# A change to a kernel

A Trainium2 kernel in Tile. Each change is traced through the code before it is run; then its result is given, and at the end why.

## The inputs

From the reference program:

~~~python
D_MODEL = 1024
BATCH = 1
SEQ = 512
DEPTH = 2
N_MIXERS = 4
HEAD_DIM = 64
ROPE_THETA = 500000.0
ROT_DIM = HEAD_DIM // 4
Q_BLOCK = 128
A_HEADS = 16
A_KV_HEADS = 4
A_WINDOW = 128
B_HEADS = 16
B_Q_RANK = 384
B_KV_RANK = 256
B_NOPE = 64
B_ROPE = 32
B_V = 64
C_HEADS = 16
C_KV_HEADS = 4
C_CMP_LEN = 32
C_CMP_STRIDE = 16
C_CMP_HIDDEN = 128
C_SEL_LEN = 64
C_N_SEL = 16
C_WINDOW = 512
D_HEADS = 8
D_SUB = 64
M_GROUPS = 4
M_PER_GROUP = 8
M_EXPERTS = M_GROUPS * M_PER_GROUP
M_TOPK = 2
M_HIDDEN = 512
LN_EPS = 1e-5
RMS_EPS = 1e-6
D_MIX = D_MODEL
N_GROUPS = 4
GROUP_WIDTH = D_MIX // N_GROUPS
N_HEADS_GROUP = GROUP_WIDTH // HEAD_DIM
CONF_KERNEL = 31
SHORT_KERNEL = 3
FFN_KERNEL = 3
D_FF = 2816
BLOCK_Q = 128
RET_CHUNK = 128
ROPE_BASE = 10000.0
NORM_EPS = 1e-6
N_IN_SLICES = 12
D_IN = N_IN_SLICES * GROUP_WIDTH
_drawn_inputs = setup_inputs
def setup_inputs(seed=0):
    out = dict(first_inputs(seed))
    for name, value in second_inputs(seed + 1).items():
        if name != "x":
            out[name + "_2"] = value
    return out
def setup_inputs(seed=0):
    import zlib
    import numpy as np
    out = dict(_drawn_inputs(seed))
    spreads = {}
    factors = {'b_q_norm': 7.01, 'b_kv_norm': 3.987, 'conf_dw_b_2': 2.848, 'conf_ln_b_2': 5.999}
    for name, (base, spread) in spreads.items():
        noise = np.random.default_rng([zlib.crc32(name.encode()), seed]).standard_normal(out[name].shape)
        drawn = base * np.exp(spread * noise) if base else spread * noise
        out[name] = jnp.asarray(drawn.astype(out[name].dtype))
    for name, factor in factors.items():
        out[name] = (out[name] * factor).astype(out[name].dtype)
    return out
~~~

## The kernel

This version passes the check below. Parts that the changes do not touch are left out, as marked.

~~~python
import math
from contextlib import ExitStack
import numpy as np
import concourse.bass as bass
import concourse.tile as tile
from concourse import mybir
from concourse.bass import ds
F32 = mybir.dt.float32
F32R = mybir.dt.float32r
BF16 = mybir.dt.bfloat16
I32 = mybir.dt.int32
U32 = mybir.dt.uint32
AF = mybir.ActivationFunctionType
ALU = mybir.AluOpType
AX = mybir.AxisListType.X
PSUM = bass.MemoryType.PSUM
T = 512
D = 1024
NT = 4
BIG = 1.0e30
LOW = -3.0e38
ALPHA = (2 * 2) ** 0.25
LN_EPS = 1e-5
RMS_EPS = 1e-6
NE = 32
CAP = 64
NB = 35
NWT = 17
# ... lines 29 to 35 stand in the diff
    pos = np.arange(T, dtype=f)
    def rope_table(inv):
        ang = (pos[:, None] * inv[None, :].astype(f)).astype(f).astype(np.float64)
        cos, sin = np.cos(ang).astype(f), np.sin(ang).astype(f)
        t = np.stack([np.concatenate([cos, cos], 1), np.concatenate([-sin, sin], 1)], 1)
        n = t.shape[2]
        return np.ascontiguousarray(t.reshape(NT, 128, 2, n).transpose(1, 0, 2, 3).reshape(128, NT * 2 * n))
    def inv_rope(rot):
        half = rot // 2
        return (f(1.0) / np.power(f(500000.0), np.arange(half, dtype=f) * f(2.0 / rot), dtype=f)).astype(f)
    c["t_rope_a"] = rope_table(inv_rope(16))
    c["t_rope_b"] = rope_table(inv_rope(32))
    c["t_rot"] = rope_table(np.power(f(10000.0), -np.arange(0, 64, 2, dtype=f) / f(64), dtype=f))
    i = np.arange(128)
    prev = np.where(i[None, :] > i[:, None], 0.0, -BIG).astype(f)
    tri = np.where(i[None, :] <= i[:, None], 0.0, -BIG).astype(f)
    stri = np.where(i[None, :] < i[:, None], 0.0, -BIG).astype(f)
    c["t_ident"] = np.eye(128, dtype=f)
    c["t_mask_a"] = np.concatenate([prev, tri], 1)
    c["t_mask_b"] = np.concatenate([np.zeros((128, 384), f), tri], 1)
    c["t_mask_s"] = np.concatenate([np.zeros((128, 384), f), stri], 1)
    c["t_upper"] = (i[:, None] < i[None, :]).astype(f)
    c["t_ones"] = np.ones((128, 128), f)
    c["t_iota"] = np.broadcast_to(np.arange(1, CAP + 1, dtype=f), (128, CAP)).copy()
    c["t_desc"] = np.broadcast_to(np.arange(8, 0, -1, dtype=f), (128, 8)).copy()
    c["t_blk"] = (i[:, None] // 64 == i[None, :] // 64).astype(f) / f(64)
    blk2 = np.zeros((128, 2), f)
    blk2[:64, 0] = 1.0 / 64
    blk2[64:, 1] = 1.0 / 64
    c["t_blk2"] = blk2
    x = np.arange(T)[None, :] - i[:, None]
    dec = []
    for h in range(4):
        lg = math.log1p(-2.0 ** (-5.0 - h))
        dec.append(np.where(x >= 0, np.exp(np.maximum(x, 0) * lg) * 0.125, 0.0))
    c["t_decay"] = np.stack(dec).astype(f)
    return c
class XT:
    def __init__(self, b, n):
        self.tiles = []
        self.grow(b, n)
    def grow(self, b, n):
        for i in range(0, n, 2):
            if n - i >= 2:
                self.tiles.append((b.bt([128, 2, T], F32R, "xh"), b.bt([128, 2, T], F32R, "xl")))
            else:
                t = b.bt([128, 2, T], F32R, "xhl")
                self.tiles.append((t[:, 0:1], t[:, 1:2]))
    def pair(self, k):
        return self.tiles[k // 2]
    def __getitem__(self, k):
        h, l = self.tiles[k // 2]
        return h[:, k % 2], l[:, k % 2]
class Build:
    def __init__(self, tc, I, out, ctx):
        self.tc, self.nc, self.I, self.out = tc, tc.nc, I, out
        nc = self.nc
        pool = lambda n, **k: ctx.enter_context(tc.tile_pool(name=n, bufs=1, **k))
        self.cst = pool("cst")
        self.bigp = pool("bigp")
        self.wtp = pool("wtp")
        self.smp = pool("smp")
        self.rt = pool("rt")
        self.psp = pool("psp", space=PSUM)
        ctx.enter_context(tc.manual_schedule())
        self.live = self.stream = self.n = 0
        self.queue, self.ready, self.taken = [], [], []
        self.prep_as = PREP["a"]
        self.h = [self.cst.tile([128, D], F32, name=f"h{c}") for c in range(NT)]
# ... lines 105 to 111 stand in the diff
            setattr(self, n, self.const("t_" + n, [128, w]))
        self.ident16 = self.cst.tile([128, 128], BF16, name="ident16")
        self.nc.vector.tensor_copy(self.ident16, self.ident)
    def const(self, name, shape):
        t = self.cst.tile(shape, F32, name=name)
        self.nc.sync.dma_start(t, self.I[name])
        return t
    def nm(self, p):
        self.n += 1
        return f"{p}{self.n}"
    def bt(self, shape, dt=F32, name="b"):
        self.live += 1
        assert self.live <= NB, "big slots"
        return self.bigp.tile(shape, dt, name=self.nm(name), tag="big", bufs=NB)
    def free(self, n=1):
        self.live -= n
        assert self.live >= 0
        self.pump()
    def wt(self, shape, dt=F32, name="w"):
        return self.wtp.tile(shape, dt, name=self.nm(name), tag="wt", bufs=NWT)
    def sm(self, cols, name="s"):
        if cols <= 16:
            return self.smp.tile([128, cols], F32, name=self.nm(name), tag="sm", bufs=40)
        return self.smp.tile([128, cols], F32, name=self.nm(name), tag="sml", bufs=8)
    def ps(self, shape, name="p", dt=F32):
        return self.psp.tile(shape, dt, name=self.nm(name), tag="ps", bufs=8)
    def push(self, specs, cap):
        self.queue.extend((sp, cap) for sp in specs)
        self.pump()
    def recap(self, cap):
        self.queue = [(sp, cap) for sp, _ in self.queue]
        self.pump()
    def pump(self):
        while self.queue:
            (parts, shape, split), cap = self.queue[0]
            cost = 2 if split else 1
            if self.live + cost + split > NB or self.stream + cost > cap:
                return
            self.queue.pop(0)
            self.live += cost
            self.stream += cost
            st = self.bigp.tile(shape, F32, name=self.nm("st"), tag="big", bufs=NB)
            for dst, src in parts:
                self.nc.sync.dma_start(dst(st), src)
            self.ready.append([st, split, cost, 0])
    def split(self, e, eng=None):
        nc = self.nc
        st, _, _, _ = e
        shape = list(st.shape)
        hi = self.bigp.tile(shape, F32R, name=self.nm("hi"), tag="big", bufs=NB)
        lo = self.bigp.tile(shape, F32R, name=self.nm("lo"), tag="big", bufs=NB)
        nc.scalar.activation(hi, st, AF.Copy)
        (eng or nc.gpsimd).tensor_tensor(out=lo, in0=st, in1=hi.bitcast(F32), op=ALU.subtract)
        e[0], e[1] = (hi, lo), False
    def part(self, name):
        self.prep_as = PREP[name]
        self.recap(self.prep_as[3])
    def prep(self, n=None, age=None, look=None):
        d = self.prep_as
        n, age, look = (d[i] if x is None else x for i, x in enumerate((n, age, look)))
        for e in self.ready[:look]:
            if n and e[1] and e[3] >= age:
                self.split(e)
                n -= 1
            e[3] += 1
    def take(self):
        assert self.ready, (self.live, self.stream)
        if self.ready[0][1]:
            self.split(self.ready[0], self.nc.vector)
        t, _, cost, _ = self.ready.pop(0)
        self.taken.append(cost)
        return t
    def done(self):
        n = sum(self.taken)
        self.taken = []
        self.stream -= n
        self.free(n)
    def spec(self, ap, k0, nk, c0, n):
        src = ap[k0 * 128:(k0 + nk) * 128, c0:c0 + n].rearrange("(k p) c -> p k c", p=128)
        return ([(lambda t: t, src)], [128, nk, n], True)
    def spec_tm(self, ap, c0, n=512, ks=None):
        ks = list(range(ap.shape[0] // 128)) if ks is None else ks
        return [self.spec(ap, ks[i], min(2, len(ks) - i), c0, n) for i in range(0, len(ks), 2)]
    def mm3(self, p, ah, al, bh, bl, first, last):
        nc = self.nc
        nc.tensor.matmul(p, ah, bh, start=first, stop=False)
        nc.tensor.matmul(p, ah, bl, start=False, stop=False)
        nc.tensor.matmul(p, al, bh, start=False, stop=last)
    def tm_block(self, xT, order, consume, n=512, lag=None, late=False, hooks={}):
        ws = []
        while len(ws) < len(order):
            hi, lo = self.take()
            ws += [(hi[:, j], lo[:, j]) for j in range(hi.shape[1])]
        for t in range(NT):
            s = slice(t * 128, (t + 1) * 128)
            if lag == 0:
                self.flush(t)
            p = self.ps([128, 512])[:, :n]
            for i, k in enumerate(order):
                (xh, xl), (wh, wl) = xT[k], ws[i]
# ... lines 212 to 217 stand in the diff
                self.done()
            if not late:
                self.prep()
            consume(t, p)
            if late:
                self.prep(1)
            yield
    def tm_block_k(self, xT, order, consume, n=512):
        pp = [self.ps([128, 512])[:, :n] for _ in range(NT)]
        for i, k in enumerate(order):
            if i % 2 == 0:
                hi, lo = self.take()
            for t in range(NT):
                s = slice(t * 128, (t + 1) * 128)
                self.mm3(pp[t], xT[k][0][:, s], xT[k][1][:, s], hi[:, i % 2], lo[:, i % 2], i == 0, i == len(order) - 1)
            if i % 2 or i == len(order) - 1:
                self.done()
                self.prep()
                if i < len(order) - 1:
                    yield
        for t in range(NT):
            consume(t, pp[t])
        yield
    def fm(self, xT, consume):
        hi, lo = self.take()
        p = self.ps([128, T])
        for k in range(8):
            self.mm3(p, hi[:, k], lo[:, k], xT[k][0], xT[k][1], k == 0, k == 7)
        self.done()
        self.prep()
        consume(p)
    def split_to(self, *parts):
        for hi, _, src in parts:
            self.nc.scalar.activation(hi, src, AF.Copy)
        for hi, lo, src in parts:
            self.nc.vector.tensor_tensor(out=lo, in0=src, in1=hi.bitcast(F32), op=ALU.subtract)
    def rstd(self, var, eps, out=None):
        nc = self.nc
        n = var.shape[1]
        r = self.sm(n)
        nc.gpsimd.tensor_scalar(r, var, eps, None, op0=ALU.add)
        nc.gpsimd.tensor_tensor(r, r, self.mhalf.to_broadcast([128, n]), op=ALU.pow)
        return r
    def brow(self, *vs):
        t = self.bt([128, D], F32, "gb")
        n = 0
        for v in vs:
            w = v.shape[-1]
            self.nc.sync.dma_start(t[:, n:n + w], v.rearrange("(o d) -> o d", o=1).broadcast_to([128, w]))
            n += w
        return t
    def ln_half(self, c, j, st):
        self.nc.vector.bn_stats(st[:, 6 * j:6 * j + 6], self.h[c][:, 512 * j:512 * j + 512])
    def ln_chunk(self, c, gb, between=None, st=None):
        nc = self.nc
        h = self.h[c]
        if st is None:
            st = self.sm(12)
            self.ln_half(c, 0, st)
        self.ln_half(c, 1, st)
        mv = self.sm(2)
        nc.vector.bn_aggr(mv, st)
        r = self.rstd(mv[:, 1:2], LN_EPS)
        nc.vector.scalar_tensor_tensor(h, h, mv[:, 0:1], gb[0], op0=ALU.subtract, op1=ALU.mult)
        if between:
            between()
        for s in (slice(0, 512), slice(512, 1024)):
            nc.vector.scalar_tensor_tensor(h[:, s], h[:, s], r, gb[1][:, s], op0=ALU.mult, op1=ALU.add)
    def rstd2(self, ss, eps):
        nc = self.nc
        r = self.sm(1)
        nc.gpsimd.tensor_tensor(r, ss[:, 0:1], ss[:, 1:2], op=ALU.add)
        nc.gpsimd.tensor_scalar(r, r, 1.0 / D, eps, op0=ALU.mult, op1=ALU.add)
        nc.gpsimd.tensor_tensor(r, r, self.mhalf, op=ALU.pow)
        return r
    def ln_parts(self, c, gb, su):
        nc = self.nc
        h = [self.h[c][:, q * 512:(q + 1) * 512] for q in range(2)]
        nm, v = self.sm(1), self.sm(2)
        nc.vector.tensor_scalar(nm, su[:, 0:1], su[:, 1:2], -1.0 / D, op0=ALU.add, op1=ALU.mult)
        for q in range(2):
            nc.scalar.activation(self.junk, h[q], AF.Square, bias=nm, accum_out=v[:, q:q + 1])
        r = self.rstd2(v, LN_EPS)
        x = [self.wt([128, 512], F32, "lm") for _ in range(2)]
        yield
        for q in range(2):
            nc.vector.scalar_tensor_tensor(x[q], h[q], nm, gb[0][:, q * 512:(q + 1) * 512], op0=ALU.add, op1=ALU.mult)
        yield
        for q in range(2):
            nc.vector.scalar_tensor_tensor(h[q], x[q], r, gb[1][:, q * 512:(q + 1) * 512], op0=ALU.mult, op1=ALU.add)
        yield
    def t_chunk(self, srcs, c):
        nc = self.nc
        if self.xT is None:
            self.xT = XT(self, 8)
        xT = self.xT
        s = slice(c * 128, (c + 1) * 128)
        for j in range(2):
            p = self.ps([128, 4, 128])
            for k in range(4):
                nc.tensor.transpose(p[:, k], srcs[j][:, k * 128:(k + 1) * 128], self.ident)
# ... lines 319 to 324 stand in the diff
    def rope(self, x, tab, nh, half):
        nc = self.nc
        n = nh * half * 2
        tmp = self.sm(n) if n <= 128 else self.wt([128, n], F32, "rp")
        tmp = tmp.rearrange("p (h d) -> p h d", d=2 * half)
        cos = tab[:, 0:1, :].to_broadcast([128, nh, 2 * half])
        s0 = tab[:, 1:2, 0:half].to_broadcast([128, nh, half])
        s1 = tab[:, 1:2, half:2 * half].to_broadcast([128, nh, half])
        nc.vector.tensor_tensor(out=tmp[:, :, 0:half], in0=x[:, :, half:2 * half], in1=s0, op=ALU.mult)
        nc.vector.tensor_tensor(out=tmp[:, :, half:2 * half], in0=x[:, :, 0:half], in1=s1, op=ALU.mult)
        nc.vector.tensor_tensor(out=x, in0=x, in1=cos, op=ALU.mult)
        nc.vector.tensor_tensor(out=x, in0=x, in1=tmp, op=ALU.add)
    def step(self, n=1):
        for _ in range(n):
            next(self.bg, None)
    def weave(self, *gens):
        gens = list(gens)
        while gens:
            for g in list(gens):
                try:
                    next(g)
                except StopIteration:
                    gens.remove(g)
    def specs_a(self):
        w = self.I["a_w_in"][0]
        s = self.spec_tm(w, 1024) + self.spec_tm(w, 0) + self.spec_tm(w, 512)
        wo = self.I["a_w_o"][0]
        o = []
        for half in range(2):
            for gp in range(2):
                v = wo[gp * 512:(gp + 1) * 512, half * 512:(half + 1) * 512].rearrange("(q f d) c -> q d f c", q=2, f=4)
                for f in (0, 2):
                    o.append(([((lambda t, q=q: t[q * 64:(q + 1) * 64]), v[q][:, f:f + 2]) for q in range(2)], [128, 2, 512], True))
        return s, o
    def layer_a(self):
        nc, I = self.nc, self.I
        s, o = self.specs_a()
        x = I["x"][0]
        self.ident = self.const("t_ident", [128, 128])
        nc.sync.dma_start(self.h[0], x[0:128])
        self.push(s[:1], 20)
        for c in range(1, NT):
            nc.sync.dma_start(self.h[c], x[c * 128:(c + 1) * 128])
        self.push(s[1:4], 20)
        rt = self.sm(128)
        nc.sync.dma_start(rt, I["t_rope_a"])
        rt = rt.rearrange("p (a b c) -> p a b c", a=NT, b=2)
        self.push(s[4:], 16)
        mask = self.wt([128, 256], F32, "mask")
        nc.sync.dma_start(mask, I["t_mask_a"])
        sink = self.sm(16)
        nc.sync.dma_start(sink, I["a_sinks"][0:1].broadcast_to([128, 16]))
        self.push(o, 12)
        xT = self.xT = XT(self, 8)
        kv = [self.bt([128, 2, 512], F32, "kv") for _ in range(2)]
        qq = [[self.bt([128, 2, 512], F32, "q") for _ in range(2)] for _ in range(2)]
        def eat(dst, nh):
            def f(t, p):
                d = dst[t // 2][:, t % 2]
                nc.scalar.copy(d, p)
                self.rope(d[:, :nh * 64].rearrange("p (h d) -> p h d", d=64)[:, :, 0:16], rt[:, t], nh, 8)
            return f
        k8 = list(range(8))
        for c in range(NT):
            self.t_chunk([self.h[c][:, 0:512], self.h[c][:, 512:1024]], c)
            if c in (0, 3):
                self.prep(1, age=0)
        for _ in self.tm_block_k(xT, k8, eat(kv, 4)):
            pass
        self.late_consts()
        q0 = self.tm_block(xT, k8, eat(qq[0], 8))
        next(q0)
        kd = [self.bt([128, 2, 4, 2, 64], F32, "kd") for _ in range(2)]
        for t in range(NT):
            src = kv[t // 2][:, t % 2, 0:256].rearrange("p (g d) -> p g d", d=64)
            for j in range(2):
                nc.gpsimd.tensor_copy(kd[t // 2][:, t % 2, :, j], src)
        kTs = [self.bt([128, 2, T], F32, "kT") for _ in range(2)]
        kT = [kTs[g // 2][:, g % 2] for g in range(4)]
        qT = []
# ... lines 405 to 467 left out
        def N_(u):
            nm, es, sums = st.pop(u)
# ... lines 470 to 479 left out
        def PT_(u):
            PT[u] = []
            nkb = width(u) // 128
            for gi in range(2):
                for kb in range(nkb):
# ... lines 485 to 489 left out
                    PT[u].append(y)
# ... lines 491 to 503 left out
        def O_(u):
            q, b = u // 4, u % 4
            po = out.pop(u)
# ... lines 507 to 545 left out
    def proj_ln(self, oT, gb, side, at, nfree):
        nc = self.nc
        st = [self.sm(12) for _ in range(NT)]
        def eat(half):
            def f(t, p):
                hc = self.h[t][:, half * 512:(half + 1) * 512]
                nc.vector.scalar_tensor_tensor(hc, hc, ALPHA, p, op0=ALU.mult, op1=ALU.add)
                if half:
                    self.ln_chunk(t, gb, st=st[t])
                    self.after(t)
# ... lines 556 to 566 left out
        self.recap(NB)
# ... lines 568 to 570 left out
    def specs_moe(self, l):
        g, u, d = self.I["moe_w_gate"][l], self.I["moe_w_up"][l], self.I["moe_w_down"][l]
        s = []
        for p in range(NE // 2):
            for w in (g, u):
                for k in (0, 2, 4, 6):
                    for e in (2 * p, 2 * p + 1):
                        s.append(([(lambda t: t, w[e].rearrange("(p k) c -> p k c", k=8)[:, k:k + 2])], [128, 2, 512], False))
            for k in range(4):
                for e in (2 * p, 2 * p + 1):
                    s.append(([(lambda t: t, d[e].rearrange("(p k) c -> p k c", k=4)[:, k:k + 1])], [128, 1, 1024], False))
# ... lines 582 to 594 left out
    def moe_x(self, c):
        nc = self.nc
        xs = self.xr[c] = []
        for j in range(2):
# ... lines 599 to 604 left out
            xs.append(x)
    def moe_logits(self, c):
        nc = self.nc
        xs = self.xr.pop(c)
# ... lines 609 to 611 left out
    def moe_route(self, c):
        nc, g = self.nc, self.rg
        pl = self.pl.pop(c)
# ... lines 615 to 707 left out
    def moe_onehot(self, st):
        nc = self.nc
        P = st["P"] = self.wt([128, NT, 2 * CAP], F32R, "P")
# ... lines 711 to 751 left out
    def moe_xT(self, st):
        nc = self.nc
        st["xT"] = []
        for kh in range(2):
# ... lines 756 to 760 left out
            st["xT"].append(x)
# ... lines 762 to 788 left out
    def moe_down(self, st, take):
# ... lines 790 to 799 left out
        for j in range(2):
# ... lines 801 to 803 left out
            st["y"].append((yh, yl))
# ... lines 805 to 895 left out
    def moe_overflow(self, l):
        nc, tc, I = self.nc, self.tc, self.I
        x = self.bigp.tile([128, 1024], F32, name=self.nm("Rx"), tag="big", bufs=NB)
# ... lines 899 to 901 left out
        with tc.If(most > CAP):
            nc.vector.tensor_copy(R, self.R)
            nc.vector.tensor_copy(Wt, self.Wt)
            with tc.For_i(0, (T - 1) // CAP, 1):
                nc.vector.tensor_scalar(R, R, float(-CAP), None, op0=ALU.add)
                with tc.For_i(0, NE // 2, 1) as p:
# ... lines 908 to 918 left out
                    dy = [self.bigp.tile([128, 1024], F32, name=self.nm("dy"), tag="big", bufs=NB) for _ in range(2)]
                    def take():
                        src, shape = next(it)
                        dy.append(dy.pop(0))
# ... lines 923 to 941 left out
    def specs_b(self):
# ... lines 943 to 946 left out
        for i in range(4):
# ... lines 948 to 951 left out
            g.append((parts, [128, 2, 2, 4, 64], True))
        o = self.spec_tm(I["b_w_o"][0], 0) + self.spec_tm(I["b_w_o"][0], 512)
        return a, g, o
    def start_b(self):
# ... lines 956 to 1009 left out
        for t in range(NT):
            rest.append(down(t))
# ... lines 1012 to 1018 left out
    def layer_b(self):
# ... lines 1020 to 1025 left out
        self.prep_as = PREP["b"]
# ... lines 1027 to 1052 left out
        def k_step(u, ws):
            if u % 2 == 0:
                ws.append(self.take())
# ... lines 1056 to 1095 left out
        def T_(u):
            qT[u] = []
            for i in range(2):
# ... lines 1099 to 1104 left out
                qT[u].append(x[:m])
# ... lines 1106 to 1108 left out
        def blocks(big, small, i):
            return [big[:, 896:1024], small[:, 256 * i:256 * i + 256], big[:, 512:896], big[:, 0:512]]
        def S_(u):
# ... lines 1112 to 1115 left out
            for i in range(2):
                big = self.bt([128, D], F32, "P")
                p2, p3 = self.ps([128, 512]), self.ps([128, 512])
                src = [p2[:, 384:512], p1[:, 256 * i:256 * i + 256], p2[:, 0:384], p3]
                dst = blocks(big, small, i)
# ... lines 1121 to 1130 left out
                P[u].append(dst)
# ... lines 1132 to 1147 left out
        def PT_(u):
            PT[u] = self.transpose_causal(P.pop(u))
            self.free(2)
        def PV_(u):
            po = self.causal_pv(PT.pop(u), lambda kb, i: V[u // 2][:, kb, 2 * (u % 2) + i])
# ... lines 1153 to 1187 left out
                yield
                PV_(u)
            self.free(2)
            yield
        gb = [self.brow(I["ln_g"][1, 0]), self.brow(I["ln_b"][1, 0])]
        self.proj_ln(oT, gb, attend(), {6: 2, 7: 1}, 0)
        self.free(8)
    def load_mix_params(self, l):
        I = self.I
        raw = self.wt([128, 256], F32, "raw")
        n = 0
        for name in ("conf_dw_w", "conf_dw_b", "conf_ln_g", "conf_ln_b", "ret_norm_g", "sc_conv_w"):
            v = I[name + "_2"][l]
            v = v if len(v.shape) == 2 else v.rearrange("(r c) -> r c", r=1)
            self.nc.sync.dma_start(raw[n:n + v.shape[0]], v)
            n += v.shape[0]
        self.raw = raw
    def load_ffn_params(self, l):
        raw = self.wt([128, 3, 128], F32, "raw")
        self.nc.sync.dma_start(raw[:44], self.I["ffn_conv_w_2"][l].rearrange("r (n p) -> n r p", p=128))
        self.raw = raw
    def columns(self, n, blocks, tag):
        nc = self.nc
        raw = self.raw if blocks == 3 else self.raw.rearrange("p (m c) -> p m c", m=blocks)
        p = self.ps([128, blocks, n])
        for m in range(blocks):
            nc.tensor.transpose(p[:, m], raw[:n, m], self.ident[:n, :n])
        t = self.rt.tile([128, blocks, n], F32, name=self.nm("cp"), tag=tag, bufs=2)
        nc.vector.tensor_copy(t, p)
        return t
    def spec_fm(self, ap, c0):
        return ([(lambda t: t, ap[:, c0:c0 + 128].rearrange("(k p) c -> p k c", p=128))], [128, 8, 128], True)
    MIX_ORDER = (2, 3, 4, 5, 0, 1, 6, 7)
    def specs_mix(self, l):
        w, wo = self.I["w_in_2"][l], self.I["w_out_2"][l]
        fm = lambda *cs: [self.spec_fm(w, c * 128) for c in cs]
        a = fm(2, 3, 0, 1)
        tm = lambda s: [self.spec(w, k, 4, s * 256, 256) for k in (0, 4)]
        b = fm(4, 6, 5, 7) + tm(4) + tm(5) + tm(6) + tm(7) + fm(20, 21, 22, 23, 16, 17, 18, 19)
        o = self.spec_tm(wo, 0, ks=self.MIX_ORDER) + self.spec_tm(wo, 512, ks=self.MIX_ORDER)
        return a, b, o
    def pre_start(self, c):
        nc = self.nc
        x = [self.wt([128, 512], F32, "xn") for _ in range(2)]
        ss = self.sm(2)
        hs = [self.h[c][:, q * 512:(q + 1) * 512] for q in range(2)]
        for q in range(2):
            nc.scalar.activation(self.junk, hs[q], AF.Square, accum_out=ss[:, q:q + 1])
        def parts():
            r = self.rstd2(ss, RMS_EPS)
            yield
            for q in range(2):
                nc.vector.scalar_tensor_tensor(x[q], hs[q], r, self.gp[:, q * 512:(q + 1) * 512], op0=ALU.mult, op1=ALU.mult)
            if c == NT - 1:
                self.free(1)
            self.later(c, lambda: self.t_chunk(x, c))
        self.pre_q = parts()
    def pre_finish(self, n=2):
        for _ in range(n):
            next(self.pre_q, None)
    def post_half(self, g, src, c, ss):
        nc = self.nc
        sg = self.wt([128, 512], F32, "sg")
        nc.scalar.activation(self.junk, src, AF.Square, accum_out=ss[:, 0:1])
        nc.vector.tensor_tensor(out=sg, in0=src, in1=g[:, 0:512], op=ALU.mult)
        return sg
    def post_norm(self, g, src, c, ss, sg):
        nc = self.nc
        x = self.wt([128, 512], F32, "pn")
        nc.scalar.activation(self.junk, src, AF.Square, accum_out=ss[:, 1:2])
        nc.vector.tensor_tensor(out=x, in0=src, in1=g[:, 512:1024], op=ALU.mult)
        nc.vector.tensor_scalar(ss[:, 2:3], ss[:, 0:1], ss[:, 1:2], 1.0 / D, op0=ALU.add, op1=ALU.mult)
        r = self.rstd(ss[:, 2:3], RMS_EPS)
        self.pre_finish(1)
        for s, y in ((slice(0, 512), sg), (slice(512, 1024), x)):
            nc.vector.scalar_tensor_tensor(self.h[c][:, s], y, r, self.h[c][:, s], op0=ALU.mult, op1=ALU.add)
    def fm_split(self, n, consume):
        ws = [self.take() for _ in range(n)]
        pp = [self.ps([128, T]) for _ in range(n)]
        for s in (slice(0, 256), slice(256, 512)):
# ... lines 1268 to 1275 stand in the diff
                    if i == n - 1:
                        self.done()
                    self.prep()
                    consume(i, p)
    def rope_to(self, dst, src, tab, nh, half):
        nc = self.nc
        n = nh * half * 2
        tmp = self.wt([128, n], F32, "rp").rearrange("p (h d) -> p h d", d=2 * half)
        nc.vector.tensor_tensor(out=tmp[:, :, 0:half], in0=src[:, :, half:2 * half], in1=tab[:, 1:2, 0:half].to_broadcast([128, nh, half]), op=ALU.mult)
        nc.vector.tensor_tensor(out=tmp[:, :, half:2 * half], in0=src[:, :, 0:half], in1=tab[:, 1:2, half:2 * half].to_broadcast([128, nh, half]), op=ALU.mult)
        nc.vector.tensor_tensor(out=dst, in0=src, in1=tab[:, 0:1, :].to_broadcast([128, nh, 2 * half]), op=ALU.mult)
        nc.gpsimd.tensor_tensor(out=dst, in0=dst, in1=tmp, op=ALU.add)
    def mix(self, l):
        nc, I = self.nc, self.I
        mask = self.wt([128, 512], F32, "smask")
        nc.sync.dma_start(mask, I["t_mask_s"])
        rot = self.wt([128, NT, 2, 64], F32, "rot")
        nc.sync.dma_start(rot.rearrange("p a b c -> p (a b c)"), I["t_rot"])
        pm = self.columns(38, 2, "cpm")
        nc.vector.tensor_scalar(pm[:, :, 0:31], pm[:, :, 0:31], 0.5, None, op0=ALU.mult)
        conv, scw = pm[:, :, 0:31], pm[:, :, 35:38]
        mT = XT(self, 0)
        mT.tiles = [None] * 4
        def put(k, hi_src, lo_eng=None):
            if mT.tiles[k // 2] is None:
                mT.tiles[k // 2] = (self.bt([128, 2, T], F32R, "mh"), self.bt([128, 2, T], F32R, "ml"))
            hi, lo = mT[k]
            nc.scalar.activation(hi, hi_src, AF.Copy)
            (lo_eng or nc.vector).tensor_tensor(out=lo, in0=hi_src, in1=hi.bitcast(F32), op=ALU.subtract)
        acc, cin = [], []
        def eat_c(i, p):
            if i < 2:
                x = self.wt([128, T], F32, "ci")
                nc.scalar.activation(x, p, AF.Tanh, scale=0.5)
                cin.append(x)
            else:
                x = cin[i - 2]
                nc.vector.scalar_tensor_tensor(x, x, 1.0, p, op0=ALU.add, op1=ALU.mult)
        def taps():
            for m in range(2):
                a, x = self.wt([128, T], F32, "acc"), cin[m]
                acc.append(a)
                nc.vector.tensor_scalar(a, x, conv[:, m, 30:31], pm[:, m, 31:32], op0=ALU.mult, op1=ALU.add)
                yield
                for s in range(1, 31):
                    nc.vector.scalar_tensor_tensor(a[:, s:], x[:, :T - s], conv[:, m, 30 - s:31 - s], a[:, s:], op0=ALU.mult, op1=ALU.add)
                    yield
        self.part("mix")
        self.fm_split(4, eat_c)
        xT = self.xT
        self.bg = taps()
        sqk = [self.bt([128, 2, T], F32, "sqk") for _ in range(2)]
        vs = self.bt([128, NT, 256], F32, "vs")
        rqt = [self.bt([128, NT, 256], F32, "rqt")]
        def sb(j):
            qT, kT = sqk[j][:, 0], sqk[j][:, 1]
            zs, zb, us, ms = self.wt([128, 2, 256], F32, "z"), [], self.wt([128, 2, 256], F32, "u"), self.wt([128, 2, 256], F32, "m")
            pp = [[self.ps([128, 512]) for _ in range(3)] for _ in range(2)]
            src = [[p[1][:, 384:512], p[2][:, 0:256], p[1][:, 0:384], p[0]] for p in pp]
            for b in (3, 2, 0, 1):
                for i in range(2):
                    r = slice(i * 64, (i + 1) * 64)
                    nc.tensor.matmul(src[i][b], qT[r, b * 128:(b + 1) * 128], kT[r, :(b + 1) * 128], start=True, stop=True)
            part = lambda big, small, i: [big[:, 896:1024], small[:, i], big[:, 512:896], big[:, 0:512]]
            z, u, m = [], [], []
            for i in range(2):
                zb.append(self.bt([128, D], F32, "z"))
                z.append(part(zb[i], zs, i))
            for i in range(2):
                for b in (3, 2, 0):
                    nc.vector.tensor_tensor(out=z[i][b], in0=src[i][b], in1=mask[:, 384 - b * 128:], op=ALU.add)
            for i in range(2):
                nc.vector.tensor_tensor(out=z[i][1], in0=src[i][1], in1=mask[:, 256:], op=ALU.add)
            yield
            ub = [self.bt([128, D], F32, "u") for _ in range(2)]
            mb = [self.bt([128, D], F32, "m") for _ in range(2)]
            if j == 0:
                nc.scalar.preload_act_table_set("natural_log_exp_and_others")
            for zz, uu, mm in ((zb[0], ub[0], mb[0]), (zb[1], ub[1], mb[1]), (zs, us, ms)):
                nc.scalar.activation(uu, zz, AF.Abs)
# ... lines 1356 to 1388 left out
        S = [sb(0), sb(1)]
# ... lines 1390 to 1392 left out
        def blocks():
# ... lines 1394 to 1396 left out
            rqt.append(self.bt([128, NT, 256], F32, "rqt"))
            yield from self.tm_block(xT, k8, eat_r(rqt[1]), 256)
            vr.append(self.bt([128, NT, 256], F32, "vr"))
# ... lines 1400 to 1439 left out
        def ret(j):
# ... lines 1441 to 1448 left out
            S = []
            for i in range(2):
                big = self.bt([128, D], F32, "S")
                S.append([big[:, 0:512], big[:, 512:896], small[:, i], big[:, 896:1024]])
# ... lines 1453 to 1466 left out
            oc.append(o)
# ... lines 1468 to 1487 left out
        def sc_c(p):
            c = self.wt([128, T], F32, "c")
            nc.scalar.copy(c, p)
            cs.append(c)
        def sc_h(p):
# ... lines 1493 to 1499 left out
            ys.append(y)
        def r_g(p):
            sg = self.wt([128, T], F32, "rsg")
            nc.scalar.activation(sg, p, AF.Silu)
            sgs.append(sg)
        def sc_b(m):
            def f(p):
                nc.vector.tensor_tensor(out=ys[m], in0=ys[m], in1=p, op=ALU.mult)
                put(6 + m, ys[m])
            return f
        def conf():
            self.step(100)
            p = self.ps([128, T])
            for m in range(2):
                nc.tensor.matmul(p, self.ones, acc[m], start=(m == 0), stop=(m == 1))
            sqs = []
            for m in range(2):
                nc.vector.scalar_tensor_tensor(acc[m], p, -1.0 / 256, acc[m], op0=ALU.mult, op1=ALU.add)
                sq = self.wt([128, T], F32, "sq")
                nc.scalar.activation(sq, acc[m], AF.Square)
                sqs.append(sq)
            yield
            var = self.ps([128, NT])
            for t in range(NT):
                for m in range(2):
                    nc.tensor.matmul(var[:, t:t + 1], sqs[m][:, t * 128:(t + 1) * 128], self.ones[:, 0:1], start=(m == 0), stop=(m == 1))
            v4 = self.sm(NT)
            nc.vector.tensor_scalar(v4, var, 1.0 / 256, None, op0=ALU.mult)
            rs = self.rstd(v4, RMS_EPS)
            yield
            p = self.ps([128, T])
            for t in range(NT):
                nc.tensor.matmul(p[:, t * 128:(t + 1) * 128], rs[:, t:t + 1].to_broadcast([128, 128]), self.ident, start=True, stop=True)
            for m in range(2):
                nc.vector.tensor_tensor(out=acc[m], in0=acc[m], in1=p, op=ALU.mult)
                nc.scalar.activation(acc[m], acc[m], AF.Silu, bias=pm[:, m, 33:34], scale=pm[:, m, 32:33])
                put(m, acc[m])
            yield
        R = [ret(0), ret(1)]
        tr_r(0)
        self.fm(xT, sc_c)
        tr_r(1)
        next(R[0])
        self.free(2)
        self.fm(xT, sc_c)
        next(R[0])
        self.fm(xT, sc_h)
        next(R[0])
        next(R[1])
        self.fm(xT, sc_h)
        next(R[0])
        next(R[1])
        self.fm(xT, r_g)
        next(R[1])
        c = conf()
        next(c)
        self.fm(xT, r_g)
        next(R[1])
        e = ret_end()
        next(e)
        next(c)
        self.fm(xT, sc_b(0))
        next(c)
        next(e)
        self.fm(xT, sc_b(1))
        next(e)
        self.free(8 + 3)
        self.load_ffn_params(l)
        self.part("mixout")
        self.out_norm(mT, self.MIX_ORDER, I["norm_mix_post_2"][l])
        self.free(8)
    def out_norm(self, xT, order, g, parts=None):
        nc = self.nc
        gpost = self.brow(g)
        self.gp = self.brow(self.pre) if self.pre is not None else None
        sg, sss = [], []
        def add(half, t, p):
            if parts is None:
                return p
            x = parts[half][t // 2][:, t % 2]
            nc.vector.tensor_tensor(out=x, in0=x, in1=p, op=ALU.add)
            return x
        def eat0(t, p):
            sss.append(self.sm(3))
            sg.append(self.post_half(gpost, add(0, t, p), t, sss[t]))
# ... lines 1585 to 1593 stand in the diff
            self.free(2)
        for _ in self.tm_block(xT, order, eat1, lag=3, late=True):
            pass
        self.free(1 if parts is None else 3)
    def transpose_causal(self, P):
        nc = self.nc
        PT = [[None] * 4, [None] * 4]
        both = None
        for i in range(2):
            for kbs in ((0,), (1, 3), (2,)):
                if kbs == (2,) and i:
                    p, x, o = both
                else:
                    p, x, o = self.ps([128, 512]), self.wt([128, 512], F32, "PT"), 0
                for kb in kbs:
                    n = (NT - kb) * 128
                    for b in range(kb, NT):
                        nc.tensor.transpose(p[:, o + (b - kb) * 128:o + (b - kb + 1) * 128], P[i][b][:, kb * 128:(kb + 1) * 128], self.ident)
                    PT[i][kb] = x[:, o:o + n]
                    o += n
                if kbs == (2,) and i == 0:
                    both = p, x, o
                    continue
                (nc.scalar.copy if (kbs[0] + i) % 2 else nc.vector.tensor_copy)(x[:, :o], p[:, :o])
        return PT
    def causal_pv(self, PT, v):
        po = self.ps([128, T])
        for kb in range(NT):
            for i in range(2):
                self.nc.tensor.matmul(po[i * 64:(i + 1) * 64, kb * 128:], v(kb, i), PT[i][kb], start=(kb == 0), stop=(kb == NT - 1))
        return po
    def specs_ffn(self, l):
        I = self.I
        u, d = I["ffn_up_2"][l], I["ffn_down_2"][l]
        up = lambda i: [self.spec_fm(u, i * 128), self.spec_fm(u, FF + i * 128)]
        dn = lambda ks: self.spec_tm(d, 0, ks=ks) + self.spec_tm(d, 512, ks=ks)
        a = sum((up(i) for i in range(FP)), []) + dn(list(range(FP)))
        b = sum((up(i) for i in range(FP, 22)), [])
        return a, b, dn(list(range(FP, 22)))
    def ffn(self, l):
        nc, I = self.nc, self.I
        cw = self.columns(44, 3, "cpf")
        aT = {}
        cc = []
        def eat(m):
            def g(p):
                y = self.wt([128, T], F32, "cv")
                nc.scalar.activation(y, p, AF.Copy, scale=cw[:, 2, m:m + 1])
                for s in (1, 2):
                    nc.vector.scalar_tensor_tensor(y[:, s:], p[:, :T - s], cw[:, 2 - s, m:m + 1], y[:, s:], op0=ALU.mult, op1=ALU.add)
                cc.append(y)
                if m < 22:
                    nc.scalar.activation(y, y, AF.Silu)
                    return
                a, b = cc[-2:]
                cc.clear()
                nc.gpsimd.tensor_tensor(out=a, in0=a, in1=b, op=ALU.mult)
                t = self.bt([128, 2, T], F32R, "a")
                aT[m - 22] = t[:, 0], t[:, 1]
                self.split_to((t[:, 0], t[:, 1], a))
            return g
        self.part("ffn")
        self.fm_split(4, lambda i, p: eat(22 * (i % 2) + i // 2)(p))
        for i in range(2, FP):
            self.fm(self.xT, eat(i))
            self.fm(self.xT, eat(22 + i))
        f = [[self.bt([128, 2, 512], F32, "f") for _ in range(2)] for _ in range(2)]
        def put(half):
            def g(t, p):
                nc.scalar.copy(f[half][t // 2][:, t % 2], p)
            return g
        for half in range(2):
            for _ in self.tm_block_k(aT, list(range(FP)), put(half)):
                pass
        self.free(FP)
        for i in range(FP, 22):
            self.fm(self.xT, eat(i))
            self.fm(self.xT, eat(22 + i))
        self.free(8)
        self.part("ffnout")
# ... lines 1674 to 1677 left out
    def run(self):
# ... lines 1679 to 1694 left out
        for l in range(2):
            self.after = to_moe(l)
# ... lines 1697 to 1716 left out
            def last(c, su):
# ... lines 1718 to 1723 left out
                def B(k):
                    next(lns[k])
                    if l:
                        self.pre_start(k)
                        self.pre_finish(1)
                        self.pq[k] = self.pre_q
# ... lines 1730 to 1768 left out
                if c == NT - 1:
                    self.pre_q = iter(())
                    self.free(2)
            self.moe_main(l, before, last)
        for l in range(2):
            a, b, o = self.specs_ffn(l)
            self.after = to_next
            self.pre = I["norm_ffn_pre_2"][l]
            self.push(a + b, 8)
            self.push(o, 8)
            self.mix(l)
            if l == 0:
                self.pre = I["norm_mix_pre_2"][1]
                a, b, o = self.specs_mix(1)
                self.push(a + b + o, 8)
            else:
                self.pre = None
                self.after = lambda c: nc.sync.dma_start(self.out[0, c * 128:(c + 1) * 128], self.h[c])
            self.ffn(l)
# ... lines 1788 to 1807 left out
~~~

## The check

Each version is built for the chip and then run in the instruction-level simulator with its race detector on. The run must end, and the outputs must be finite and agree with the reference within bounds. A version can fail by a data race, a semaphore race, a deadlock, NaN or inf, wrong values, a read of memory that it has not written, or a refusal by the build. The simulator fills memory that was never written with NaN and refuses most reads of bytes that still belong to an earlier tile. Tile gives a tile its slot at its first write; tiles of one tag take their slots in the order in which the code first writes them, while other ready work may be reordered; a deadlock over slots is found when the kernel is built.

## Change 1, to the kernel above

~~~diff
--- before.py
+++ after.py
@@ -29,7 +29,8 @@
 OVERFLOW = True
 FF = 2816
 FP = 14
-PREP = {"a": (2, 1, 4, 8), "b": (2, 1, 4, 8), "mix": (1, 0, 4, 12), "mixout": (1, 0, 4, 16), "ffn": (2, 1, 4, 8), "ffnout": (1, 0, 4, 14)}
+PREP = {"a": (1, 0, 5, 8), "b": (1, 0, 3, 8), "mix": (2, 1, 5, 12), "mixout": (1, 0, 4, 14), "ffn": (1, 1, 8, 8), "ffnout": (2, 0, 6, 12)}
+FL = 2
 def host_constants():
     c = {}
     f = np.float32
@@ -105,7 +106,7 @@
         self.mhalf = self.cst.tile([128, 1], F32, name="mhalf")
         self.junk = self.cst.tile([128, 512], BF16, name="junk")
         nc.vector.memset(self.mhalf, -0.5)
-        self.tq, self.pre_q = [], iter(())
+        self.tq, self.pre_q, self.deferred = [], iter(()), []
         self.bg = iter(())
     def late_consts(self):
         for n, w in (("ones", 128), ("iota", CAP), ("desc", 8), ("upper", 128), ("blk", 128), ("blk2", 2)):
@@ -212,6 +213,7 @@
                 self.mm3(p, xh[:, s], xl[:, s], wh, wl, i == 0, i == len(order) - 1)
                 if i == len(order) - 3 and lag is not None:
                     self.flush(t + 1 - lag)
+                    self.run_deferred()
                 for f in hooks.get((t, i), ()):
                     f()
             if t == NT - 1:
@@ -319,6 +321,9 @@
             self.split_to(*((*(x[:, :, s] for x in xT.pair(4 * j + k)), p[:, k:k + 2]) for k in (0, 2)))
     def later(self, c, fn):
         self.tq.append((c, fn))
+    def run_deferred(self):
+        while self.deferred:
+            self.deferred.pop(0)()
     def flush(self, upto=NT):
         while self.tq and self.tq[0][0] <= upto:
             self.tq.pop(0)[1]()
@@ -1268,8 +1273,9 @@
             self.flush(1 if s.start == 0 else 3)
             xT = self.xT
             for i, ((hi, lo), p) in enumerate(zip(ws, pp)):
-                if i == 2 and s.start == 0:
+                if i == FL and s.start == 0:
                     self.flush(2)
+                    self.run_deferred()
                 for k in range(8):
                     self.mm3(p[:, s], hi[:, k], lo[:, k], xT[k][0][:, s], xT[k][1][:, s], k == 0, k == 7)
                 if s.start:
@@ -1585,9 +1591,14 @@
         def eat1(t, p):
             self.pre_finish(1)
             self.post_norm(gpost, add(1, t, p), t, sss[t], sg[t])
-            self.after(t)
-            if t == NT - 1:
-                self.pre_finish()
+            if self.pre is None:
+                self.after(t)
+                return
+            def go():
+                self.after(t)
+                if t == NT - 1:
+                    self.pre_finish()
+            self.deferred.append(go)
         for _ in self.tm_block_k(xT, order, eat0):
             pass
         if parts is not None:
~~~

### Trace

1. Diff, in order.
 - `PREP`: new split counts, ages, look-aheads and stream caps (tag "big", no new operand). `FL = 2` is a new name.
 - `__init__`: adds the list `self.deferred`.
 - `tm_block`: after `self.flush(t + 1 - lag)`, also `self.run_deferred()`.
 - `run_deferred`: pops and calls every entry.
 - `fm_split`: `i == FL` replaces `i == 2`, and `run_deferred()` follows `flush(2)`.
 - `eat1` in `out_norm`: with `self.pre` not None, `self.after(t)` and the last `pre_finish()` go into a closure `go` put on `self.deferred`.

2. `PREP`. Can a larger split count overrun the 35 slots of "big"? `pump` requires `self.live + cost + split > NB` to be false, so a split entry reserves one slot beyond its cost of 2. In `split`, the staging tile, `hi` and `lo` are three tiles, and the staging tile's last read is the subtract. Two splits in one `prep` come one after the other, so the second can take what the first staging tile gave up. `look` only slices `self.ready`; a slice past the end is harmless. Caps 14, 12 and 8 are no larger than the old 16, 14 and 8, and "a", "b" and "mix" keep theirs. This hunk changes pace only.

3. `FL`. `fm_split(4, ...)` is the printed use, in `mix` and `ffn`; `i == 2` occurs once at `s.start == 0`. The value is the old one, so `flush(2)` stays where it was.

4. `out_norm`, trips 0 to 2. Does deferring upset the `pre_q` sequence? `order` has 8 entries in `mix`, so the hook is at i = 5. At t = 0 the list is empty. `eat1(0)` runs `post_norm`, which writes `h[0]`, then queues go(0). In block t = 1 at i = 5, `flush(-1)` does nothing and go(0) calls `self.after(0)`. `eat1(1)` then runs `pre_finish(1)` and, through `post_norm`, another. If `after` starts `parts` of chunk 0, those two steps give `rstd2` and then `later(0, ...)`, as in the old order. Block t = 2 runs go(1), block t = 3 runs go(2), and `eat1(3)` finishes chunk 2. `h[t]` is written before go(t) in each case. These trips hold.

5. Last trip, t = 3. `eat1(3)` appends go(3), and `tm_block` has no further block. Nothing at the end of `out_norm` drains the list. The next call is in `fm_split` at i = 2, `s.start == 0`, of the next `ffn` or `mix`. Is that soon enough for the data? The first half, columns 0:256, needs chunks 0 and 1, which `flush(t + 1 - lag)` has delivered in blocks t = 2 and t = 3. `flush(2)` comes next, then go(3) with `pre_finish()` (two steps), and `flush(3)` at `s.start == 256` emits the transposes before columns 256:512 are read. On timing alone, it closes.

6. What does go(3) call at that later moment? The closure holds `self.after(t)`, an attribute lookup made when it runs, while `run` reassigns the attribute between stages. The three handovers:
 - mix(0) to ffn(0): before `mix(0)`, `self.after = to_next`. After it, for l == 0, only `self.pre` and the queue change. go(3) runs `to_next(3)`. `self.gp`, which `pre_start` uses, is still the tile made in mix(0)'s `out_norm`. Correct.
 - ffn(0) to mix(1): `self.after = to_next` is assigned again and `self.pre` becomes `norm_ffn_pre_2[1]`; `gp` was loaded in ffn(0)'s `out_norm`. Correct.
 - mix(1) to ffn(1): `eat1` inside `mix(1)` sees `self.pre` not None, so go(3) is queued. After `mix(1)` returns, the else branch sets `self.pre = None` and `self.after = lambda c: nc.sync.dma_start(self.out[0, ...], self.h[c])`. `ffn(1)` then calls `fm_split`, and go(3) calls that lambda with c = 3.

7. Following the third handover. The lambda copies `h[3]` rows to the output early; `ffn(1)`'s own `eat1` stores the same rows again, and Tile orders the two DRAM writes. The body of `to_next` is left out, but the normalised-chunk path is printed: `pre_start` is what registers `later(c, lambda: self.t_chunk(x, c))`. Chunks 0 to 2 got it through `to_next` in `mix(1)`; for chunk 3 `to_next` is never called. The `pre_finish()` in go(3) uses `next(self.pre_q, None)` on chunk 2's generator, already spent, so it is silent.

8. Does anything else write chunk 3? `flush(3)` finds `tq` empty. `t_chunk(x, 3)` is the writer of `x[:, :, 384:512]` of the hi and lo tiles. Second half of `fm_split` in `ffn(1)`: `mm3(p[:, s], hi[:, k], lo[:, k], xT[k][0][:, s], xT[k][1][:, s], ...)` with s = 256:512 reads columns 256:383, written by chunk 2, and 384:511, written by nobody for this XT. Each tile is [128, 2, 512], and `mT` and the streamed weights used the same "big" slots earlier. So those bytes belong to an earlier tile or were never written. The reset of `self.xT` is left out; `t_chunk` builds `XT(self, 8)` when it is None, and mix(1)'s `self.free(8 + 3)` gives back the old one, so a fresh set is what the printed lines imply.

9. Could the build stop first over slots? `pre_start`'s `self.free(1)` at c == 3 is skipped, so `live` stays one high. In `ffn(1)`: xT 8, leaked 1, a 14, f 4, stream at most 8 gives 35, equal to `NB`; `assert self.live <= NB` holds. Later stages hold fewer: after `free(FP)` the sum is 13 + 8 a tiles + 8 of stream = 29. No printed assertion trips.

10. Semaphores and PSUM banks: no manual wait or increment is added. Tile derives dependencies for the moved instructions, which use the same engines and operand types as before. Nothing new there.

11. Weighing: the late lookup of `self.after` in go(3) at mix(1) to ffn(1) is certain on every schedule, being fixed at trace time. Its first effect is the matmul in `ffn(1)` that reads columns 384:512 of an xT nobody filled. The forecast is a refused read of unwritten or stale tile bytes, ahead of any comparison of values.

Verdict before the run: it reads memory that it has not written, or goes out of bounds (chance of passing: 4 in 100).

### Result

The version read memory that it had not written, or went out of bounds.

~~~text
RuntimeError: Attempt to read data for sbuf tensor xh3892_18313 (id: 2684) accessed memory that's potentially conflicting with
  - st3833_17971 (line 154, 
~~~

## Trying a fix

Steps 6 to 8 found this fault: go(3) looks up `self.after` too late. The refused tile xh3892 is a hi half from `XT.grow`; line 154, in the cut message, is `pump`'s allocation of st3833, the earlier holder. Binding the callback in `eat1` keeps the delay.

~~~diff
--- before.py
+++ after.py
@@ -1595,6 +1595,7 @@
                 self.after(t)
                 return
+            after = self.after
             def go():
-                self.after(t)
+                after(t)
                 if t == NT - 1:
                     self.pre_finish()
~~~

go(3) from `mix(1)` now calls `to_next(3)`, so its `pre_finish()` registers chunk 3 and `flush(3)` writes columns 384:512 before the second half reads them. `pre_start` also regains its `free(1)`, so `live` no longer stays one high. `self.gp` is still the tile of `mix(1)`. The remaining risk is the left-out body of `to_next`: should it read `self.pre`, it would find None. The two earlier handovers keep their callbacks, so passing is likely. Chance of passing: 88 in 100.

The patched version passed the check.

The run confirms the callback binding; the patched version was not run on a chip. The patch cures the fault and gives up nothing of the change: `go` still runs late, and only its callable is fixed at append time. That `to_next(3)` reaches `pre_start` and its `free(1)` was a guess at left-out lines, which the pass supports. No run tested the `PREP` hunk alone. The printed lines show no second place to mend.

## Why change 1 failed

The rule that decides is Python's: an attribute named in a closure is looked up when the closure runs. Before the change `eat1` called `self.after(t)` inside `out_norm`, so `run` could not reassign it first.

The result on a chip would be wrong too: the program omits chunk 3's transposes, so its matmuls would take leftover bytes as activations. Not run on a chip.

The trace in hindsight. The forecast was right. Step 6 decided it, by following the handover from `mix(1)` to `ffn(1)`, and step 8 followed it to the read of columns 384:512.

Step 2 counts the caps rightly. Its words "a split entry reserves one slot beyond its cost of 2" are false: `pump` tests for the third slot once but adds only `cost` to `self.live`, so a later `bt` may take that slot. The patched version leaves this as it was, and it has no part in the fault of this run.

Steps 6 to 8 rested on the left-out body of `to_next` and reset of `self.xT`; the message's `xh` tile over an `st` tile and the pass of the patched version support both. Step 9's sum of 35 is one possible peak and was not measured; the build did finish.

Step 11 calls the matmul the "first effect" of the late lookup, which is not so: as step 7 found, go(3) first issues an early store of `h[3]`. That store does no lasting harm, since `ffn(1)` writes the same rows again; the matmul is the first use of the missing chunk.

To carry over. When a call is moved into a closure that runs later, check whether each attribute it looks up, here `self.after`, is reassigned between the append and the call, and follow the last entry of the queue across every stage boundary.
